# A change to a kernel

A Trainium2 kernel in Tile. Each change is traced through the code before it is run; then its result is given, and at the end why.

## The inputs

From the reference program:

~~~python
D_MODEL = 2048
BATCH = 1
SEQ = 256
DEPTH = 1
GLA_VALUE_WIDTH = D_MODEL // 2
GLA_HEADS = 4
GLA_DV = GLA_VALUE_WIDTH // GLA_HEADS
GLA_DK = GLA_DV // 2
GLA_KEY_WIDTH = GLA_HEADS * GLA_DK
GLA_GATE_RANK = 16
GLA_GATE_NORMALIZER = 16.0
HGRN_WIDTH = D_MODEL // 2
HGRN_EXPAND = 128
HGRN_HEADS = HGRN_WIDTH // HGRN_EXPAND
HGRN_DV = HGRN_WIDTH // HGRN_HEADS
CHUNK = 64
D_FF = 5504
EPS = 1e-6
SPLIT_SIZES = (
    GLA_KEY_WIDTH,
    GLA_KEY_WIDTH,
    GLA_VALUE_WIDTH,
    GLA_VALUE_WIDTH,
    GLA_GATE_RANK,
    HGRN_WIDTH,
    HGRN_WIDTH,
    HGRN_WIDTH,
    HGRN_WIDTH,
    D_MODEL,
    D_MODEL,
)
IN_WIDTH = 2 * GLA_KEY_WIDTH + 2 * GLA_VALUE_WIDTH + GLA_GATE_RANK + 4 * HGRN_WIDTH + 2 * D_MODEL
kernel_name = "hybrid_gla_hgrn2_macaron_sandwich"
_drawn_inputs = setup_inputs
def setup_inputs(seed: int = 0) -> dict:
    key = jax.random.key(seed)
    ks = jax.random.split(key, 24)
    def dense(k, shape, fan_in):
        return jax.random.normal(k, shape, jnp.float32) * (fan_in ** -0.5)
    def gain(k, shape):
        return 1.0 + 0.05 * jax.random.normal(k, shape, jnp.float32)
    return {
        "x": jax.random.normal(ks[0], (BATCH, SEQ, D_MODEL), jnp.float32),
        "ffn1_pre_norm": gain(ks[1], (DEPTH, D_MODEL)),
        "ffn1_w_gate": dense(ks[2], (DEPTH, D_MODEL, D_FF), D_MODEL),
        "ffn1_w_up": dense(ks[3], (DEPTH, D_MODEL, D_FF), D_MODEL),
        "ffn1_w_down": dense(ks[4], (DEPTH, D_FF, D_MODEL), D_FF),
        "ffn1_post_norm": gain(ks[5], (DEPTH, D_MODEL)),
        "mix_pre_norm": gain(ks[6], (DEPTH, D_MODEL)),
        "w_in": dense(ks[7], (DEPTH, D_MODEL, IN_WIDTH), D_MODEL),
        "gla_w_gk_up": dense(ks[8], (DEPTH, GLA_GATE_RANK, GLA_KEY_WIDTH), GLA_GATE_RANK),
        "gla_b_gk": 0.02 * jax.random.normal(ks[9], (DEPTH, GLA_KEY_WIDTH), jnp.float32),
        "gla_norm": gain(ks[10], (DEPTH, GLA_DV)),
        "hgrn_lb_logits": 0.1 * jax.random.normal(ks[11], (DEPTH + 1, HGRN_WIDTH), jnp.float32),
        "hgrn_norm": gain(ks[12], (DEPTH, HGRN_DV)),
        "w_branch_gla": dense(ks[13], (DEPTH, GLA_VALUE_WIDTH, D_MODEL), GLA_VALUE_WIDTH),
        "w_branch_hgrn": dense(ks[14], (DEPTH, HGRN_WIDTH, D_MODEL), HGRN_WIDTH),
        "b_branch_gates": 0.02 * jax.random.normal(ks[15], (DEPTH, 2, D_MODEL), jnp.float32),
        "w_out": dense(ks[16], (DEPTH, D_MODEL, D_MODEL), D_MODEL),
        "mix_post_norm": gain(ks[17], (DEPTH, D_MODEL)),
        "ffn2_pre_norm": gain(ks[18], (DEPTH, D_MODEL)),
        "ffn2_w_gate": dense(ks[19], (DEPTH, D_MODEL, D_FF), D_MODEL),
        "ffn2_w_up": dense(ks[20], (DEPTH, D_MODEL, D_FF), D_MODEL),
        "ffn2_w_down": dense(ks[21], (DEPTH, D_FF, D_MODEL), D_FF),
        "ffn2_post_norm": gain(ks[22], (DEPTH, D_MODEL)),
    }
def setup_inputs(seed=0):
    import zlib
    import numpy as np
    out = dict(_drawn_inputs(seed))
    spreads = {}
    factors = {'gla_b_gk': 8.0, 'hgrn_lb_logits': 8.0, 'b_branch_gates': 8.0, 'ffn2_post_norm': 3.583}
    for name, (base, spread) in spreads.items():
        noise = np.random.default_rng([zlib.crc32(name.encode()), seed]).standard_normal(out[name].shape)
        drawn = base * np.exp(spread * noise) if base else spread * noise
        out[name] = __import__('jax').numpy.asarray(drawn.astype(out[name].dtype))
    for name, factor in factors.items():
        out[name] = (out[name] * factor).astype(out[name].dtype)
    return out
~~~

## The kernel

This version passes the check below. Parts that the changes do not touch are left out, as marked.

~~~python
from contextlib import ExitStack
import concourse.bass as bass
import concourse.tile as tile
from concourse import mybir
from concourse._compat import with_exitstack
F32 = mybir.dt.float32
F32R = mybir.dt.float32r
BF16 = mybir.dt.bfloat16
U8 = mybir.dt.uint8
AF = mybir.ActivationFunctionType
ALU = mybir.AluOpType
AX = mybir.AxisListType
P = 128
D = 2048
NT = 2
KT = D // P
DFF = 5504
FKT = DFF // P
EPS = 1e-6
CB = 512
GATE_NORMALIZER = 16.0
LEVELS = (1, 2, 4, 8, 16, 32, 64)
TAIL = 4
LINE = 256
RW = -(-2 * (16 + CB) * 4 // LINE) * LINE // 4
STEPS = ((3, 2, 2, 2), (6, 2, 2, 2))
RING = 5
AHEAD = 3
SUMS = (1, 3, 4, 6)
O_GQ, O_GK, O_GV, O_GO, O_CODE = 0, 512, 1024, 2048, 3072
O_HQ, O_HF, O_HI, O_HO, O_ZG, O_ZH = 3088, 4112, 5136, 6160, 7184, 9232
class Side:
    def __init__(self):
        self.light, self.heavy, self.due = [], [], False
    def _step(self, queue, g):
        try:
            next(g)
        except StopIteration:
            queue.remove(g)
    def spawn(self, g):
        self.light.append(g)
        self._step(self.light, g)
    def pump(self):
        for g in list(self.light):
            self._step(self.light, g)
        self.due = len(self.heavy) < 2 or not self.due
        if self.due:
            for g in self.heavy[:2]:
                self._step(self.heavy, g)
    def flush(self):
        while self.light:
            for g in list(self.light):
                self._step(self.light, g)
    def until(self, ready):
        while not ready():
            self.pump()
@with_exitstack
def kernel_body(ctx: ExitStack, tc: tile.TileContext, a: dict, out: bass.AP):
    nc = tc.nc
    side = Side()
    const = ctx.enter_context(tc.tile_pool(name="const", bufs=1))
    hpool = ctx.enter_context(tc.tile_pool(name="hpool", bufs=1))
    tpool = ctx.enter_context(tc.tile_pool(name="tpool", bufs=1))
    ring = ctx.enter_context(tc.tile_pool(name="ring", bufs=RING))
    rows = ctx.enter_context(tc.tile_pool(name="rows", bufs=3))
    small = ctx.enter_context(tc.tile_pool(name="small", bufs=4))
    work = ctx.enter_context(tc.tile_pool(name="work", bufs=2))
    psum = ctx.enter_context(tc.tile_pool(name="psum", bufs=8, space=bass.MemoryType.PSUM))
    uid, last = [0], [None]
    def nm(s):
        uid[0] += 1
        return f"{s}_{uid[0]}"
    def ps_tile(s="ps"):
        return psum.tile([P, CB], F32, tag="ps", name=nm(s))
    h = [[hpool.tile([P, CB], F32, name=f"h{t}_{n}") for n in range(4)] for t in range(NT)]
    nhalf = const.tile([P, 4], F32, name="nhalf")
    nc.vector.memset(nhalf, -0.5)
    warm = const.tile([P, 1], F32, name="warm")
    wcol = const.tile([P, KT], F32, name="wcol")
    ident = const.tile([P, P], F32, name="ident")
    nc.scalar.dma_start(ident, a["c_ident"])
    small.tile([P, 32], F32, tag="fill", name="fill", bufs=1)
    def ring_alloc(w):
        hi, lo = [ring.tile([P, RW], F32R, tag=s, name=nm(s))[:, :2 * w]
                  .rearrange("p (i c) -> p i c", i=2) for s in ("whi", "wlo")]
        return [(hi, lo)]
    def wload(src: bass.AP, w: int, apart=False):
        raw = ring.tile([P, RW], F32, tag="raw", name=nm("raw"))[:, :2 * w].rearrange(
            "p (i c) -> p i c", i=2)
        for i in range(2) if apart else [slice(0, 2)]:
            nc.sync.dma_start(raw[:, i, :], src[:, i, :])
        return raw, apart
    def wchunk(src: bass.AP, w: int, alloc=ring_alloc, raw=None):
        raw, apart = raw or wload(src, w)
        parts = alloc(w)
        if len(parts) == 1:
            hi, lo = parts[0]
            for i in range(2) if apart else [slice(0, 2)]:
                split_into(hi[:, i, :], lo[:, i, :], raw[:, i, :])
            return [(hi[:, i, :], lo[:, i, :]) for i in range(2)]
        for i, (hi, lo) in enumerate(parts):
            split_into(hi, lo, raw[:, i, :])
        return parts
    def split_into(hi, lo, src):
        last[0] = nc.scalar.activation(hi, src, AF.Copy)
        nc.vector.tensor_tensor(lo, src, hi.bitcast(F32), op=ALU.subtract)
    def mm3(ps, x, w, start, stop):
        (xhi, xlo), (whi, wlo) = x, w
        nc.tensor.matmul(ps, lhsT=xhi, rhs=whi, start=start, stop=False)
        nc.tensor.matmul(ps, lhsT=xlo, rhs=whi, start=False, stop=False)
        nc.tensor.matmul(ps, lhsT=xhi, rhs=wlo, start=False, stop=stop)
    def gemm_block(w_dram, c0, w, lhs, nkt=KT, held=None, raws=(), ready=()):
        raws, ready = list(raws), list(ready)
        nb = -(-w // CB)
        pss = [[ps_tile(f"mm{t}") for _ in range(nb)] for t in range(NT)]
        def chunk(k0, alloc):
            if ready:
                return ready.pop(0)
            raw = raws.pop(0) if raws else None
            return wchunk(w_dram[k0 * P:(k0 + 2) * P, c0:c0 + w].rearrange("(k p) c -> p k c", p=P),
                          w, alloc, raw)
        def mm(t, k0, parts):
            for i, part in enumerate(parts):
                kt = k0 + i
                x = lhs(t, kt)
                for j, ps in enumerate(pss[t]):
                    sl = slice(j * (w // nb), (j + 1) * (w // nb))
                    mm3(ps[:, :w // nb], x, (part[0][:, sl], part[1][:, sl]),
                        kt == 0, kt == nkt - 1)
# ... lines 130 to 146 left out
    def operand_sums(x, new_part, out):
        yield
        n = len(SUMS)
        groups = [(slice(2 * u0, 2 * u1 + 1, 2 * (u1 - u0)), slice(g, g + 2))
                  for g, (u0, u1) in zip(range(0, n, 2), zip(SUMS[::2], SUMS[1::2]))]
        free = []
        def view():
            if not free:
                t = row_tile("sums")
                free.extend(t[:, i, :n * P].rearrange("p (k c) -> p k c", c=P) for i in range(3))
            return free.pop(0)
        ab = []
        for t in range(NT):
            for i in range(2):
                ab.append(view())
                for k, g in groups:
                    k = slice(k.start + i, k.stop + i, k.step)
                    nc.vector.tensor_tensor(ab[-1][:, g, :], x[0][t][:, k, :].bitcast(F32),
                                            x[1][t][:, k, :].bitcast(F32), op=ALU.add)
                yield
        a11, a12, a21, a22 = ab
        d, s2, s3, s4 = [view() for _ in range(4)]
        nc.vector.tensor_tensor(d, a22, a21, op=ALU.subtract)
        nc.vector.scalar_tensor_tensor(s2, d, -1.0, a11, op0=ALU.mult, op1=ALU.subtract)
        yield
        nc.vector.tensor_tensor(s3, a11, a21, op=ALU.subtract)
        nc.vector.tensor_tensor(s4, a12, s2, op=ALU.add)
        for name, s in (("d", d), ("s2", s2), ("s3", s3), ("s4", s4)):
            yield
            hi, lo = [new_part(i).rearrange("p i c -> p (i c)")[:, :n * P]
                      .rearrange("p (k c) -> p k c", c=P) for i in range(2)]
            split_into(hi, lo, s)
            out[name] = hi, lo
    def gemm_pair(ws, c0, w, lhs, sums, ready):
        c = [[ps_tile(f"c{t}{i}") for i in range(2)] for t in range(NT)]
        p = {}
        begun = set()
        nu = KT // 2
        def part(name, u):
            hi, lo = sums[name]
            i = SUMS.index(u)
            return hi[:, i, :], lo[:, i, :]
        def product(ps, x, wp, key, stop=False):
            mm3(ps[:, :w], x, wp, key not in begun, stop)
            begun.add(key)
        def block(i, kt):
            return ws[i][kt * P:(kt + 1) * P, c0:c0 + w]
        def load(i, k0, c0=c0, w=w):
            return wload(ws[i][k0 * P:(k0 + 2) * P, c0:c0 + w].rearrange("(k p) c -> p k c", p=P), w)
        def split(i, k0, c0=c0, w=w):
            return wchunk(None, w, raw=load(i, k0, c0, w))
        def add(o, x, y, op=ALU.add):
            nc.vector.tensor_tensor(o, x, y, op=op)
        for u in range(nu):
            k0 = 2 * u
            last_sum = u == SUMS[-1]
            if u not in SUMS:
                if u or not ready:
                    ready = [split(0, k0)] + ([split(1, k0)] if u == nu - 1 else [])
                if u == nu - 1:
                    p1, p5, p6, p7 = [p[s][:, :w] for s in ("p1", "p5", "p6", "p7")]
                    t0, t1 = row_tile("psum"), row_tile("psum")
                    r00, ru, r10 = [t0[:, i, :w] for i in range(3)]
                    r01, r11 = [t1[:, i, :w] for i in range(2)]
                    nc.scalar.copy(r00, p1)
                    add(ru, r00, p6)
                    add(r10, ru, p7)
                    add(t1[:, 0:2, :w], t0[:, 1:3, :w],
                        p5.unsqueeze(1).broadcast_to([P, 2, w]))
                for i in range(2):
                    parts = ready.pop(0) if ready else split(i, k0)
                    for t in range(NT):
                        for j in range(2):
                            product(c[t][i], lhs(t, k0 + j), parts[j], (t, i),
                                    u == nu - 1 and j == 1)
                    side.pump()
                continue
            ra, rb = [ring.tile([P, RW], F32, tag="raw", name=nm("raw"))[:, :2 * w]
                      .rearrange("p (i c) -> p i c", i=2) for _ in range(2)]
            wsum, hi, lo = [row_tile(n, d)[:, :, :w] for n, d in
                            (("wsum", F32), ("wsumh", F32R), ("wsuml", F32R))]
            nc.sync.dma_start(ra[:, 0, :], block(0, k0))
            nc.sync.dma_start(ra[:, 1, :], block(1, k0 + 1))
            for i in range(2):
                nc.sync.dma_start(wsum[:, i, :], block(1, k0))
                nc.gpsimd.dma_start(wsum[:, i, :], block(i, k0 + i), accum_op=ALU.add)
            nc.sync.dma_start(rb[:, 1, :], block(0, k0 + 1))
            first = wchunk(None, w, raw=(ra, False))
            add(rb[:, 0, :], wsum[:, 0, :], ra[:, 1, :])
            add(wsum[:, 2, :], rb[:, 0, :], rb[:, 1, :])
            second = wchunk(None, w, raw=(rb, False))
            split_into(hi, lo, wsum)
            third = [(hi[:, i, :], lo[:, i, :]) for i in range(3)]
            if not p:
                for name in ("p1", "p6", "p5", "p7"):
                    p[name] = ps_tile(name)
            product(p["p1"], lhs(0, k0), first[0], "p1", last_sum)
            product(c[0][1], part("s4", u), first[1], (0, 1))
            product(c[0][0], lhs(0, k0 + 1), second[1], (0, 0))
            side.pump()
            product(p["p6"], part("s2", u), second[0], "p6", last_sum)
            product(p["p5"], part("d", u), third[0], "p5", last_sum)
            product(p["p7"], part("s3", u), third[1], "p7", last_sum)
            product(c[1][0], lhs(1, k0 + 1), third[2], (1, 0))
            side.pump()
# ... lines 252 to 254 left out
        for (t, i), x, op in (((0, 0), r00, ALU.add), ((1, 0), r10, ALU.add),
                              ((0, 1), r01, ALU.subtract), ((1, 1), r11, ALU.subtract)):
            add(c[t][i][:, :w], c[t][i][:, :w], x, op)
        return *[[c[t][i] for t in range(NT)] for i in range(2)], ready
    def row_tile(s, dt=F32):
        return rows.tile([P, 3, CB], dt, tag="row", name=nm(s))
    def load_bcast(t, name, n, after):
        with tc.issue_after(after.ins):
            nc.scalar.dma_start(t, a[name][:, n * CB:(n + 1) * CB].broadcast_to([P, CB]))
    def rstd(ss, n, width, tag):
        v = small.tile([P, width], F32, tag=f"{tag}v", name=nm("v"))
        nc.gpsimd.tensor_scalar(v, ss, 1.0 / n, EPS, op0=ALU.mult, op1=ALU.add)
        r = small.tile([P, width], F32, tag=f"{tag}r", name=nm("r"))
        nc.gpsimd.tensor_tensor(r, v, nhalf[:, :width], op=ALU.pow)
        return r
    def transpose4(dst_ps, src, n=4):
        for i in range(n):
            nc.tensor.transpose(dst_ps[:, i * P:(i + 1) * P], src[:, i * P:(i + 1) * P], ident)
    def tiles4(x):
        return x.rearrange("p (k c) -> p k c", c=P)
    def new_xT():
        x = [None] * NT, [None] * NT, [0] * NT
        for t in range(NT):
            alloc_xT(x, t)
        return x
    def alloc_xT(x, t):
        for part, s in zip(x, ("xhi", "xlo")):
            part[t] = tpool.tile([P, KT, P], F32R, tag=f"{s}{t}", name=nm(f"{s}{t}"))
    def lhs_of(x):
        def lhs(t, kt):
            side.until(lambda: x[2][t] > kt)
            return x[0][t][:, kt, :], x[1][t][:, kt, :]
        return lhs
    def to_T(x, t, n, src):
        ps = ps_tile()
        transpose4(ps, src)
        sl = slice(4 * n, 4 * n + 4)
        split_into(x[0][t][:, sl, :], x[1][t][:, sl, :], tiles4(ps))
        x[2][t] = 4 * n + 4
    def rstd4(ss, scale, tag):
        c = 1.0 / (D * scale * scale)
        v = small.tile([P, 4], F32, tag=f"{tag}v", name=nm("v"))
        nc.gpsimd.tensor_tensor(v[:, 0:1], ss[:, 0:1], ss[:, 1:2], op=ALU.add)
        nc.gpsimd.tensor_tensor(v[:, 1:2], v[:, 0:1], ss[:, 2:3], op=ALU.add)
        nc.gpsimd.tensor_scalar(v[:, 2:3], v[:, 1:2], c, EPS / (scale * scale),
                                op0=ALU.mult, op1=ALU.add)
        nc.gpsimd.tensor_scalar(v[:, 3:4], ss[:, 3:4], c, v[:, 2:3], op0=ALU.mult, op1=ALU.add)
        r = small.tile([P, 1], F32, tag=f"{tag}r", name=nm("r"))
        nc.gpsimd.tensor_tensor(r, v[:, 3:4], nhalf[:, :1], op=ALU.pow)
        return r
    def square(src, ss, n):
        sq = work.tile([P, CB], BF16, tag="sq", name=nm("sq"), bufs=1)
        nc.scalar.activation(sq, src, AF.Square, accum_out=ss[:, n:n + 1])
    def first_norm(x, rs, wcol):
        ss = [small.tile([P, 4], F32, tag="ss2", name=nm("ss2")) for _ in range(NT)]
        def piece(t, n):
            ps = ps_tile()
            transpose4(ps, h[t][n])
            for k in range(4 * n, 4 * n + 4):
                hi, lo, src = x[0][t][:, k, :], x[1][t][:, k, :], ps[:, k % 4 * P:(k % 4 + 1) * P]
                w = wcol[:, k:k + 1]
                nc.scalar.activation(hi, src, AF.Copy, scale=w)
                nc.vector.scalar_tensor_tensor(lo, src, w, hi.bitcast(F32),
                                               op0=ALU.mult, op1=ALU.subtract)
            x[2][t] = 4 * n + 4
        def squares(*tns):
            for t, n in tns:
                square(h[t][n], ss[t], n)
# ... lines 323 to 339 left out
    def out_proj(w_dram, nkt, lhs, post, scale, pre, homes, following):
        acc = [[None] * 4 for _ in range(NT)]
        wpost, wpre, free = [], [], []
        nxt, rs, ready = ([None] * NT, [None] * NT, [0] * NT), [None, None], []
        def load(kt, hf, alloc=ring_alloc):
            return wchunk(w_dram[kt * P:(kt + 1) * P, hf * 1024:(hf + 1) * 1024]
                          .rearrange("p (n c) -> p n c", n=2), CB, alloc)
        def mm(t, n, kt, parts):
            if acc[t][n] is None:
                acc[t][n] = ps_tile(f"acc{t}{n}")
            mm3(acc[t][n], lhs(t, kt), parts[n % 2], kt == 0, kt == nkt - 1)
        order = [(kt, hf) for hf in range(2) for kt in range(2)]
        order += [(kt, hf) for kt in range(2, nkt - TAIL) for hf in range(2)]
        for i, (kt, hf) in enumerate(order):
# ... lines 354 to 358 left out
                        t3 = row_tile("row")
# ... lines 360 to 367 left out
        tail = [[(kt, load(kt, hf, homes[hf * TAIL + i]))
                 for i, kt in enumerate(range(nkt - TAIL, nkt))] for hf in range(2)]
        def finish(t, ss):
            r1 = rstd4(ss, scale, "n1")
            def settle(n):
                nc.vector.scalar_tensor_tensor(h[t][n], acc[t][n], r1, h[t][n],
                                               op0=ALU.mult, op1=ALU.add)
            if pre is None:
                for n in range(4):
                    settle(n)
                    eng = nc.sync if n % 2 else nc.scalar
                    eng.dma_start(out[t * P:(t + 1) * P, n * CB:(n + 1) * CB], h[t][n])
                return
            ss2 = small.tile([P, 4], F32, tag="ss2", name=nm("ss2"))
            alloc_xT(nxt, t)
            us = []
            def ahead(n):
                settle(n)
                u = work.tile([P, CB], F32, tag="tmp", name=nm("u"), bufs=3)
                nc.vector.tensor_tensor(u, h[t][n], wpre[n], op=ALU.mult)
                us.append(u)
            ahead(0)
            ahead(1)
            for n, steps in enumerate(STEPS[t]):
                for _ in range(steps):
                    yield
                to_T(nxt, t, n, us[n])
                if n < 2:
                    ahead(n + 2)
                else:
                    for m in (2 * n - 4, 2 * n - 3):
                        square(h[t][m], ss2, m)
            rs[t] = rstd4(ss2, 1.0, f"n2{t}")
        for t in range(NT):
            ss = small.tile([P, 4], F32, tag="ss", name=nm("ss"))
# ... lines 403 to 412 left out
            side.spawn(finish(t, ss))
        return nxt, rs, ready
    def ffn(pre, x, rs, post, pre_next, begin=None, ready=(), following=None):
        with ExitStack() as fctx:
            fwork = fctx.enter_context(tc.tile_pool(name=nm("fwork"), bufs=2, reuse_waits="tile"))
            fpool = fctx.enter_context(tc.tile_pool(name=nm("fpool"), bufs=1, reuse_waits="tile"))
            raws = begin() if begin else ()
            def held(w):
                hi, lo = [fpool.tile([P, 2, w], F32R, tag="hT", name=nm("held"), bufs=11)
                          for _ in range(2)]
                return [(hi, lo)]
            xl = lhs_of(x)
            hT, sums = [], {}
            def new_part(i):
                s = ("hkhi", "hklo")[i]
                return fwork.tile([P, 2, NT * P], F32R, tag=s, name=nm(s), bufs=4)
            def finish(t, f0, w, u, s):
                hn = fwork.tile([P, CB], F32, tag="hn", name=nm("hn"))
                nc.vector.scalar_tensor_tensor(hn[:, :w], u[:, :w], rs[t], s[:, :w],
                                               op0=ALU.mult, op1=ALU.mult)
                yield
                tp = ps_tile()
                transpose4(tp, hn, w // P)
                nc.scalar.activation(hT[f0 // CB][:, :w // P, t * P:(t + 1) * P],
                                     tiles4(tp[:, :w]), AF.Copy)
            for f0 in range(0, DFF, CB):
# ... lines 439 to 447 left out
                for t in range(NT):
                    st = fwork.tile([P, CB], F32, tag="silu", name=nm("silu"))
# ... lines 450 to 454 left out
                hT.append(fpool.tile([P, 4, NT * P], F32, tag="hT", name=nm("hT"), bufs=11))
                for t in range(NT):
                    side.spawn(finish(t, f0, w, u[t], s[t]))
            parts = {}
            def lhs(t, kt):
                g2 = kt // 2
                if g2 not in parts:
                    n = min(2, FKT - g2 * 2)
                    hi, lo = new_part(0), new_part(1)
                    c = g2 % 2 * 2
                    split_into(hi[:, :n, :], lo[:, :n, :], hT[g2 // 2][:, c:c + n, :])
                    parts[g2] = hi, lo
                hi, lo = parts[g2]
                return hi[:, kt % 2, t * P:(t + 1) * P], lo[:, kt % 2, t * P:(t + 1) * P]
            def in_x(i):
                def alloc(w):
                    s = ("xhi1", "xlo1")[i]
                    t = tpool.tile([P, KT, P], F32R, tag=s, name=nm("held"))
                    v = t.rearrange("p k c -> p (k c)").rearrange("p (s i c) -> p s i c", s=2, i=2)
                    return [(v[:, 0], v[:, 1])]
                return alloc
            homes = [in_x(0), in_x(1)] + [ring_alloc] * 2 + [held] * 4
            return out_proj(a[pre + "_w_down"], FKT, lhs, post, 0.5, pre_next, homes, following)
    def mixer(x, rs, ready, following):
        xl = lhs_of(x)
        w_in = a["w_in"]
        with ExitStack() as mctx:
            mp = mctx.enter_context(tc.tile_pool(name="mp", bufs=1, reuse_waits="tile"))
            mp.tile([P, 56], F32, name="mfill")
            b2 = mctx.enter_context(tc.tile_pool(name="b2", bufs=1, reuse_waits="tile"))
            oT, state = {}, {}
            def blk(s, dt=F32):
                return b2.tile([P, CB], dt, tag="b", name=nm(s), bufs=30)
            def held(w):
                return [(blk("held", F32R), blk("held", F32R)) for _ in range(2)]
            q = gemm_block(w_in, O_GQ, CB, xl, held=held, ready=ready)
            diag = mp.tile([P, P], U8, name="diag")
# ... lines 492 to 496 left out
            masks = mp.tile([P, masked, 4, 64], U8, name="masks")
# ... lines 498 to 506 left out
            lb = mp.tile([P, 8], F32, name="lb")
            lc = mp.tile([P, 8], F32, name="lc")
            lm = mp.tile([P, 8], F32, name="lm")
# ... lines 510 to 520 left out
            gnorm = mp.tile([P, 256], F32, name="gnorm")
            nc.scalar.dma_start(gnorm, a["gla_norm"].broadcast_to([P, 256]))
            hnorm = mp.tile([P, P], F32, name="hnorm")
            nc.scalar.dma_start(hnorm, a["hgrn_norm"].broadcast_to([P, P]))
            gk = mp.tile([17, CB], F32, name="gk")
# ... lines 526 to 528 left out
            for t in range(NT):
                r = mp.tile([P, 1], F32, name=f"rq{t}")
                nc.vector.tensor_scalar_mul(r, rs[t], float(P) ** -0.5)
                rq.append(r)
            def transposed(src, dst):
                yield
                tp = ps_tile()
                transpose4(tp, src)
                nc.scalar.copy(dst, tp)
            def scaled(ps, sc, s):
                dst = blk(s)
                nc.scalar.activation(dst, ps, AF.Copy, scale=sc)
                return dst
            def silu(ps, r, sg):
                nc.scalar.activation(sg, ps, AF.Sigmoid, scale=r)
                nc.vector.scalar_tensor_tensor(sg, ps, r, sg, op0=ALU.mult, op1=ALU.mult)
                return sg
            def gate(ps, r, normw, width, s):
                sg = silu(ps, r, blk(s))
                v = sg.rearrange("p (h c) -> p h c", c=width)
                nc.vector.tensor_tensor(
                    v, v, normw.unsqueeze(1).broadcast_to([P, CB // width, width]), op=ALU.mult)
                return sg
            def spawn_T(srcs, s):
                dsts = []
                for src in srcs:
                    dsts.append(blk(s))
                    side.spawn(transposed(src, dsts[-1]))
                return dsts
            def attention(t, qT, kT, fT, vs, gates, dv, br, b0):
# ... lines 559 to 571 left out
                    def halves(x):
                        v = x.rearrange("p (b s c) -> p b s c", s=2, c=c)
                        return v[:, :, 0, :], v[:, :, 1, :]
# ... lines 575 to 621 left out
                for b in range(nb):
# ... lines 623 to 644 left out
                    ss = small.tile([P, hpb], F32, tag="oss", name=nm("oss"))
# ... lines 646 to 662 left out
            def o_lhs(br):
                def lhs(t, kt):
                    hi, lo = oT[br, t, kt // 4]
                    return hi[:, kt % 4, :], lo[:, kt % 4, :]
                return lhs
            def branch_gate(off, row, n):
                bt = blk("bg")
                nc.scalar.dma_start(
                    bt, a["b_branch_gates"][row:row + 1, n * CB:(n + 1) * CB].broadcast_to([P, CB]))
                z = gemm_block(w_in, off + n * CB, CB, xl)
                sz = []
                for t in range(NT):
                    s = blk("sz")
                    nc.vector.scalar_tensor_tensor(s, z[t], rs[t], bt, op0=ALU.mult, op1=ALU.add)
                    nc.scalar.activation(s, s, AF.Sigmoid)
                    sz.append(s)
                return sz
# ... lines 680 to 778 left out
            def merge(t, n, b):
                s, m = szs[n][t], ms[n][t]
                nc.vector.tensor_tensor(s, b, s, op=ALU.mult)
                nc.vector.tensor_tensor(m, m, s, op=ALU.add)
                yield
                to_T(mT, t, n, m)
# ... lines 785 to 792 left out
    wrow = work.tile([P, CB], F32, tag="tmp", name="wrow", bufs=3)[:KT, :P]
    nc.scalar.dma_start(wrow, a["ffn1_pre_norm"][0].rearrange("(k p) -> k p", p=P))
    x, rs = new_xT(), [None, None]
    def begin():
        raws = []
        def load_h(*ns):
            for n in ns:
                for t in range(NT):
                    nc.sync.dma_start(h[t][n], a["x"][t * P:(t + 1) * P, n * CB:(n + 1) * CB])
        def load_w(*cs):
            for c in cs:
                raws.append(wload(a["ffn1_w_gate"][2 * c * P:2 * (c + 1) * P, :CB]
                                  .rearrange("(k p) c -> p k c", p=P), CB, apart=c == 0))
# ... lines 806 to 812 left out
        idle = work.tile([P, CB], F32R, tag="tmp", name="idle", bufs=3)
        nc.gpsimd.memset(idle.bitcast(F32), 0.0)
        ps = ps_tile()
        for _ in range(7):
# ... lines 817 to 822 left out
    def first_of(w_dram, c0):
        def chunk(i):
            return wchunk(w_dram[2 * i * P:2 * (i + 1) * P, c0:c0 + CB]
                          .rearrange("(k p) c -> p k c", p=P), CB)
        return chunk
    x, rs, ready = ffn("ffn1", x, rs, "ffn1_post_norm", "mix_pre_norm", begin,
                       following=first_of(a["w_in"], O_GQ))
    x, rs, ready = mixer(x, rs, ready, first_of(a["ffn2_w_gate"], 0))
    ffn("ffn2", x, rs, "ffn2_post_norm", None, ready=ready)
    side.flush()
_ROWS = ["ffn1_pre_norm", "ffn1_post_norm", "mix_pre_norm", "gla_b_gk", "gla_norm", "hgrn_norm",
         "mix_post_norm", "ffn2_pre_norm", "ffn2_post_norm", "hgrn_lb_logits"]
_MATS = ["x", "ffn1_w_gate", "ffn1_w_up", "ffn1_w_down", "w_in", "gla_w_gk_up", "w_branch_gla",
         "w_branch_hgrn", "b_branch_gates", "w_out", "ffn2_w_gate", "ffn2_w_up", "ffn2_w_down"]
def _constants():
    import numpy as np
    i = np.arange(P)
    masks = []
    for c in [c for c in LEVELS if c < 32]:
        right = i[i % (2 * c) >= c]
        masks.append(np.equal.outer(i // (2 * c), right // (2 * c)) & (i % (2 * c) < c)[:, None])
    return {"c_ident": np.eye(P, dtype=np.float32), "c_masks": np.stack(masks).astype(np.float32)}
def kernel(**inputs):
# ... lines 846 to 858 left out
    for name, v in given.items():
        arrays[f"in_{name}_dram"] = v
        args[name] = nc.dram_tensor(f"in_{name}_dram", v.shape, _mybir.dt.from_np(v.dtype),
                                    kind="ExternalInput").ap()
    shape = tuple(inputs["x"].shape)
    o = nc.dram_tensor("out_0_dram", shape[1:], _mybir.dt.from_np(_np.dtype("float32")),
# ... lines 865 to 870 left out
~~~

## The check

Each version is built for the chip and then run in the instruction-level simulator with its race detector on. The run must end, and the outputs must be finite and agree with the reference within bounds. A version can fail by a data race, a semaphore race, a deadlock, NaN or inf, wrong values, a read of memory that it has not written, or a refusal by the build. The simulator fills memory that was never written with NaN and refuses most reads of bytes that still belong to an earlier tile. Tile gives a tile its slot at its first write; tiles of one tag take their slots in the order in which the code first writes them, while other ready work may be reordered; a deadlock over slots is found when the kernel is built.

## Change 1, to the kernel above

~~~diff
--- before.py
+++ after.py
@@ -26,7 +26,9 @@
 STEPS = ((3, 2, 2, 2), (6, 2, 2, 2))
 RING = 5
 AHEAD = 3
-SUMS = (1, 3, 4, 6)
+SUMS = (2, 4, 6)
+DSUMS = (3, 7, 11, 15)
+DTAIL = 7
 O_GQ, O_GK, O_GV, O_GO, O_CODE = 0, 512, 1024, 2048, 3072
 O_HQ, O_HF, O_HI, O_HO, O_ZG, O_ZH = 3088, 4112, 5136, 6160, 7184, 9232
 class Side:
@@ -144,11 +146,14 @@
                 side.pump()
             side.flush()
         return pss if nb > 1 else [ps[0] for ps in pss]
+    def four_sums(a11, a12, a21, a22, d, s2, s3, s4):
+        nc.vector.tensor_tensor(d, a22, a21, op=ALU.subtract)
+        nc.vector.scalar_tensor_tensor(s2, d, -1.0, a11, op0=ALU.mult, op1=ALU.subtract)
+        nc.vector.tensor_tensor(s3, a11, a21, op=ALU.subtract)
+        nc.vector.tensor_tensor(s4, a12, s2, op=ALU.add)
     def operand_sums(x, new_part, out):
         yield
         n = len(SUMS)
-        groups = [(slice(2 * u0, 2 * u1 + 1, 2 * (u1 - u0)), slice(g, g + 2))
-                  for g, (u0, u1) in zip(range(0, n, 2), zip(SUMS[::2], SUMS[1::2]))]
         free = []
         def view():
             if not free:
@@ -159,103 +164,108 @@
         for t in range(NT):
             for i in range(2):
                 ab.append(view())
-                for k, g in groups:
-                    k = slice(k.start + i, k.stop + i, k.step)
-                    nc.vector.tensor_tensor(ab[-1][:, g, :], x[0][t][:, k, :].bitcast(F32),
-                                            x[1][t][:, k, :].bitcast(F32), op=ALU.add)
+                k = slice(2 * SUMS[0] + i, None, 2 * (SUMS[1] - SUMS[0]))
+                nc.vector.tensor_tensor(ab[-1], x[0][t][:, k, :].bitcast(F32),
+                                        x[1][t][:, k, :].bitcast(F32), op=ALU.add)
                 yield
         a11, a12, a21, a22 = ab
         d, s2, s3, s4 = [view() for _ in range(4)]
-        nc.vector.tensor_tensor(d, a22, a21, op=ALU.subtract)
-        nc.vector.scalar_tensor_tensor(s2, d, -1.0, a11, op0=ALU.mult, op1=ALU.subtract)
-        yield
-        nc.vector.tensor_tensor(s3, a11, a21, op=ALU.subtract)
-        nc.vector.tensor_tensor(s4, a12, s2, op=ALU.add)
+        four_sums(a11, a12, a21, a22, d, s2, s3, s4)
         for name, s in (("d", d), ("s2", s2), ("s3", s3), ("s4", s4)):
             yield
             hi, lo = [new_part(i).rearrange("p i c -> p (i c)")[:, :n * P]
                       .rearrange("p (k c) -> p k c", c=P) for i in range(2)]
             split_into(hi, lo, s)
             out[name] = hi, lo
+    def add(o, x, y, op=ALU.add):
+        nc.vector.tensor_tensor(o, x, y, op=op)
+    class Blocks:
+        def __init__(self, block, w, lhs, part):
+            self.block, self.w, self.lhs, self.part = block, w, lhs, part
+            self.c = [[ps_tile(f"c{t}{i}") for i in range(2)] for t in range(NT)]
+            self.p, self.begun = {}, set()
+        def product(self, key, x, wp, stop=False):
+            ps = self.p[key] if key in self.p else self.c[key[0]][key[1]]
+            mm3(ps[:, :self.w], x, wp, key not in self.begun, stop)
+            self.begun.add(key)
+        def plain(self, kts, t, i, parts, stop=False):
+            for kt, wp in zip(kts, parts):
+                self.product((t, i), self.lhs(t, kt), wp, stop and kt == kts[-1])
+        def seven(self, u, last):
+            w, k0 = self.w, 2 * u
+            ra, rb = [ring.tile([P, RW], F32, tag="raw", name=nm("raw"))[:, :2 * w]
+                      .rearrange("p (i c) -> p i c", i=2) for _ in range(2)]
+            wsum, hi, lo = [row_tile(n, d)[:, :, :w] for n, d in
+                            (("wsum", F32), ("wsumh", F32R), ("wsuml", F32R))]
+            nc.sync.dma_start(ra[:, 0, :], self.block(0, k0))
+            nc.sync.dma_start(ra[:, 1, :], self.block(1, k0 + 1))
+            nc.sync.dma_start(rb[:, 0, :], self.block(1, k0))
+            nc.sync.dma_start(rb[:, 1, :], self.block(0, k0 + 1))
+            first = wchunk(None, w, raw=(ra, False))
+            add(wsum[:, 0:2, :], ra, rb[:, 0:1, :].broadcast_to([P, 2, w]))
+            add(rb[:, 0, :], wsum[:, 0, :], ra[:, 1, :])
+            add(wsum[:, 2, :], rb[:, 0, :], rb[:, 1, :])
+            second = wchunk(None, w, raw=(rb, False))
+            split_into(hi, lo, wsum)
+            third = [(hi[:, i, :], lo[:, i, :]) for i in range(3)]
+            if not self.p:
+                for name in ("p1", "p6", "p5", "p7"):
+                    self.p[name] = ps_tile(name)
+            self.product("p1", self.lhs(0, k0), first[0], last)
+            self.product((0, 1), self.part("s4", u), first[1])
+            self.product((0, 0), self.lhs(0, k0 + 1), second[1])
+            side.pump()
+            self.product("p6", self.part("s2", u), second[0], last)
+            self.product("p5", self.part("d", u), third[0], last)
+            self.product("p7", self.part("s3", u), third[1], last)
+            self.product((1, 0), self.lhs(1, k0 + 1), third[2])
+            side.pump()
+        def share(self):
+            w = self.w
+            p1, p5, p6, p7 = [self.p[s][:, :w] for s in ("p1", "p5", "p6", "p7")]
+            t0, t1 = row_tile("psum"), row_tile("psum")
+            r00, ru, r10 = [t0[:, i, :w] for i in range(3)]
+            nc.scalar.copy(r00, p1)
+            add(ru, r00, p6)
+            add(r10, ru, p7)
+            add(t1[:, 0:2, :w], t0[:, 1:3, :w], p5.unsqueeze(1).broadcast_to([P, 2, w]))
+            self.spare = t1[:, 2, :]
+            self.r = {(0, 0): (r00, ALU.add), (1, 0): (r10, ALU.add),
+                      (0, 1): (t1[:, 0, :w], ALU.subtract), (1, 1): (t1[:, 1, :w], ALU.subtract)}
+        def close(self, t, i):
+            c = self.c[t][i][:, :self.w]
+            add(c, c, *self.r[t, i])
     def gemm_pair(ws, c0, w, lhs, sums, ready):
-        c = [[ps_tile(f"c{t}{i}") for i in range(2)] for t in range(NT)]
-        p = {}
-        begun = set()
         nu = KT // 2
         def part(name, u):
             hi, lo = sums[name]
             i = SUMS.index(u)
             return hi[:, i, :], lo[:, i, :]
-        def product(ps, x, wp, key, stop=False):
-            mm3(ps[:, :w], x, wp, key not in begun, stop)
-            begun.add(key)
-        def block(i, kt):
-            return ws[i][kt * P:(kt + 1) * P, c0:c0 + w]
-        def load(i, k0, c0=c0, w=w):
-            return wload(ws[i][k0 * P:(k0 + 2) * P, c0:c0 + w].rearrange("(k p) c -> p k c", p=P), w)
+        b = Blocks(lambda i, kt: ws[i][kt * P:(kt + 1) * P, c0:c0 + w], w, lhs, part)
         def split(i, k0, c0=c0, w=w):
-            return wchunk(None, w, raw=load(i, k0, c0, w))
-        def add(o, x, y, op=ALU.add):
-            nc.vector.tensor_tensor(o, x, y, op=op)
+            raw = wload(ws[i][k0 * P:(k0 + 2) * P, c0:c0 + w].rearrange("(k p) c -> p k c", p=P), w)
+            return wchunk(None, w, raw=raw)
         for u in range(nu):
             k0 = 2 * u
-            last_sum = u == SUMS[-1]
-            if u not in SUMS:
-                if u or not ready:
-                    ready = [split(0, k0)] + ([split(1, k0)] if u == nu - 1 else [])
-                if u == nu - 1:
-                    p1, p5, p6, p7 = [p[s][:, :w] for s in ("p1", "p5", "p6", "p7")]
-                    t0, t1 = row_tile("psum"), row_tile("psum")
-                    r00, ru, r10 = [t0[:, i, :w] for i in range(3)]
-                    r01, r11 = [t1[:, i, :w] for i in range(2)]
-                    nc.scalar.copy(r00, p1)
-                    add(ru, r00, p6)
-                    add(r10, ru, p7)
-                    add(t1[:, 0:2, :w], t0[:, 1:3, :w],
-                        p5.unsqueeze(1).broadcast_to([P, 2, w]))
-                for i in range(2):
-                    parts = ready.pop(0) if ready else split(i, k0)
-                    for t in range(NT):
-                        for j in range(2):
-                            product(c[t][i], lhs(t, k0 + j), parts[j], (t, i),
-                                    u == nu - 1 and j == 1)
-                    side.pump()
+            if u in SUMS:
+                b.seven(u, u == SUMS[-1])
                 continue
-            ra, rb = [ring.tile([P, RW], F32, tag="raw", name=nm("raw"))[:, :2 * w]
-                      .rearrange("p (i c) -> p i c", i=2) for _ in range(2)]
-            wsum, hi, lo = [row_tile(n, d)[:, :, :w] for n, d in
-                            (("wsum", F32), ("wsumh", F32R), ("wsuml", F32R))]
-            nc.sync.dma_start(ra[:, 0, :], block(0, k0))
-            nc.sync.dma_start(ra[:, 1, :], block(1, k0 + 1))
+            if u or not ready:
+                ready = [split(0, k0)] + ([split(1, k0)] if u == nu - 1 else [])
+            if u == nu - 1:
+                b.share()
             for i in range(2):
-                nc.sync.dma_start(wsum[:, i, :], block(1, k0))
-                nc.gpsimd.dma_start(wsum[:, i, :], block(i, k0 + i), accum_op=ALU.add)
-            nc.sync.dma_start(rb[:, 1, :], block(0, k0 + 1))
-            first = wchunk(None, w, raw=(ra, False))
-            add(rb[:, 0, :], wsum[:, 0, :], ra[:, 1, :])
-            add(wsum[:, 2, :], rb[:, 0, :], rb[:, 1, :])
-            second = wchunk(None, w, raw=(rb, False))
-            split_into(hi, lo, wsum)
-            third = [(hi[:, i, :], lo[:, i, :]) for i in range(3)]
-            if not p:
-                for name in ("p1", "p6", "p5", "p7"):
-                    p[name] = ps_tile(name)
-            product(p["p1"], lhs(0, k0), first[0], "p1", last_sum)
-            product(c[0][1], part("s4", u), first[1], (0, 1))
-            product(c[0][0], lhs(0, k0 + 1), second[1], (0, 0))
-            side.pump()
-            product(p["p6"], part("s2", u), second[0], "p6", last_sum)
-            product(p["p5"], part("d", u), third[0], "p5", last_sum)
-            product(p["p7"], part("s3", u), third[1], "p7", last_sum)
-            product(c[1][0], lhs(1, k0 + 1), third[2], (1, 0))
-            side.pump()
+                parts = ready.pop(0) if ready else split(i, k0)
+                for t in range(NT):
+                    b.plain((k0, k0 + 1), t, i, parts, u == nu - 1)
+                side.pump()
         c1 = c0 + w
         if c1 < DFF:
             ready = [split(i, 0, c1, min(CB, DFF - c1)) for i in range(2)]
-        for (t, i), x, op in (((0, 0), r00, ALU.add), ((1, 0), r10, ALU.add),
-                              ((0, 1), r01, ALU.subtract), ((1, 1), r11, ALU.subtract)):
-            add(c[t][i][:, :w], c[t][i][:, :w], x, op)
-        return *[[c[t][i] for t in range(NT)] for i in range(2)], ready
+        for i in range(2):
+            for t in range(NT):
+                b.close(t, i)
+        return *[[b.c[t][i] for t in range(NT)] for i in range(2)], ready
     def row_tile(s, dt=F32):
         return rows.tile([P, 3, CB], dt, tag="row", name=nm(s))
     def load_bcast(t, name, n, after):
@@ -337,6 +347,37 @@
         squares((0, 3), (1, 3))
         for t in range(NT):
             rs[t] = rstd4(ss[t], 1.0, f"n2{t}")
+    def settled(t, acc, ss, scale, pre, wpre, nxt, rs):
+        r1 = rstd4(ss, scale, "n1")
+        def settle(n):
+            nc.vector.scalar_tensor_tensor(h[t][n], acc[t][n], r1, h[t][n],
+                                           op0=ALU.mult, op1=ALU.add)
+        if pre is None:
+            for n in range(4):
+                settle(n)
+                eng = nc.sync if n % 2 else nc.scalar
+                eng.dma_start(out[t * P:(t + 1) * P, n * CB:(n + 1) * CB], h[t][n])
+            return
+        ss2 = small.tile([P, 4], F32, tag="ss2", name=nm("ss2"))
+        alloc_xT(nxt, t)
+        us = []
+        def ahead(n):
+            settle(n)
+            u = work.tile([P, CB], F32, tag="tmp", name=nm("u"), bufs=3)
+            nc.vector.tensor_tensor(u, h[t][n], wpre[n], op=ALU.mult)
+            us.append(u)
+        ahead(0)
+        ahead(1)
+        for n, steps in enumerate(STEPS[t]):
+            for _ in range(steps):
+                yield
+            to_T(nxt, t, n, us[n])
+            if n < 2:
+                ahead(n + 2)
+            else:
+                for m in (2 * n - 4, 2 * n - 3):
+                    square(h[t][m], ss2, m)
+        rs[t] = rstd4(ss2, 1.0, f"n2{t}")
     def out_proj(w_dram, nkt, lhs, post, scale, pre, homes, following):
         acc = [[None] * 4 for _ in range(NT)]
         wpost, wpre, free = [], [], []
@@ -367,37 +408,6 @@
                 side.flush()
         tail = [[(kt, load(kt, hf, homes[hf * TAIL + i]))
                  for i, kt in enumerate(range(nkt - TAIL, nkt))] for hf in range(2)]
-        def finish(t, ss):
-            r1 = rstd4(ss, scale, "n1")
-            def settle(n):
-                nc.vector.scalar_tensor_tensor(h[t][n], acc[t][n], r1, h[t][n],
-                                               op0=ALU.mult, op1=ALU.add)
-            if pre is None:
-                for n in range(4):
-                    settle(n)
-                    eng = nc.sync if n % 2 else nc.scalar
-                    eng.dma_start(out[t * P:(t + 1) * P, n * CB:(n + 1) * CB], h[t][n])
-                return
-            ss2 = small.tile([P, 4], F32, tag="ss2", name=nm("ss2"))
-            alloc_xT(nxt, t)
-            us = []
-            def ahead(n):
-                settle(n)
-                u = work.tile([P, CB], F32, tag="tmp", name=nm("u"), bufs=3)
-                nc.vector.tensor_tensor(u, h[t][n], wpre[n], op=ALU.mult)
-                us.append(u)
-            ahead(0)
-            ahead(1)
-            for n, steps in enumerate(STEPS[t]):
-                for _ in range(steps):
-                    yield
-                to_T(nxt, t, n, us[n])
-                if n < 2:
-                    ahead(n + 2)
-                else:
-                    for m in (2 * n - 4, 2 * n - 3):
-                        square(h[t][m], ss2, m)
-            rs[t] = rstd4(ss2, 1.0, f"n2{t}")
         for t in range(NT):
             ss = small.tile([P, 4], F32, tag="ss", name=nm("ss"))
             for n in range(4):
@@ -410,7 +420,85 @@
                 if following is not None and t == 0 and n < AHEAD:
                     ready.append(following(n))
                 side.pump()
-            side.spawn(finish(t, ss))
+            side.spawn(settled(t, acc, ss, scale, pre, wpre, nxt, rs))
+        return nxt, rs, ready
+    def down_proj(w_dram, nkt, lhs, sums_of, post, pre, wpost, ys, homes, following):
+        acc = [[None] * 4 for _ in range(NT)]
+        wpre = []
+        nxt, rs, ready = ([None] * NT, [None] * NT, [0] * NT), [None, None], []
+        ss = [small.tile([P, 4], F32, tag="ss", name=nm("ss")) for _ in range(NT)]
+        parts = {}
+        def part(name, u):
+            hi, lo = parts[u]
+            i = ("d", "s2", "s3", "s4").index(name)
+            return hi[:, i, :], lo[:, i, :]
+        def split(hf, kt, alloc=ring_alloc):
+            return wchunk(w_dram[kt * P:(kt + 1) * P, hf * 1024:(hf + 1) * 1024]
+                          .rearrange("p (n c) -> p n c", n=2), CB, alloc)
+        def weigh(t, n):
+            square(acc[t][n], ss[t], n)
+            o = acc[t][n]
+            if n < 2:
+                o = ys()
+            nc.vector.tensor_tensor(o, acc[t][n], wpost[n], op=ALU.mult)
+            acc[t][n] = o
+        ahead = []
+        for hf in range(2):
+            lhs_h = lhs()
+            b = Blocks(lambda i, kt: w_dram[kt * P:(kt + 1) * P,
+                                            (2 * hf + i) * CB:(2 * hf + i + 1) * CB],
+                       CB, lhs_h, part)
+            n = nkt - DTAIL if hf else nkt
+            kt = 0
+            while kt < n:
+                u = kt // 2
+                if not hf and u + 1 in DSUMS:
+                    parts[u + 1] = sums_of(u + 1)
+                if u in DSUMS:
+                    b.seven(u, u == DSUMS[-1])
+                    kt += 2
+                    continue
+                chunk = ahead.pop(0) if ahead else split(hf, kt)
+                if kt == 2 * DSUMS[-1] + 2:
+                    ahead = [split(hf, kt + 1)]
+                    b.share()
+                if not hf and kt in (8, 9, 10, 11):
+                    load_bcast(wpost[kt - 8], post, kt - 8, last[0])
+                if hf and pre is not None and kt == 2 * DSUMS[-1] + 3:
+                    t3 = row_tile("row")
+                    wpre += [t3[:, j, :] for j in range(3)] + [b.spare]
+                    for j in range(4):
+                        nc.gpsimd.dma_start(
+                            wpre[j], a[pre][:, j * CB:(j + 1) * CB].broadcast_to([P, CB]))
+                for t in range(NT):
+                    for i in range(2):
+                        b.plain((kt,), t, i, chunk[i:i + 1], kt == nkt - 1)
+                if not hf and kt == 1:
+                    side.flush()
+                kt += 1
+            if not hf:
+                ahead = [split(1, kt) for kt in range(2)]
+                for t in range(NT):
+                    for i in range(2):
+                        b.close(t, i)
+                        acc[t][i] = b.c[t][i]
+                        weigh(t, i)
+        tail = [(kt, split(1, kt, homes[i])) for i, kt in enumerate(range(nkt - DTAIL, nkt))]
+        for t in range(NT):
+            for n in (2, 3):
+                for i, (kt, chunk) in enumerate(tail):
+                    b.plain((kt,), t, n - 2, chunk[n - 2:n - 1], kt == nkt - 1)
+                    if i % 2:
+                        side.pump()
+                    if following is not None and t == 0 and i == 3 * (n - 2):
+                        ready.append(following(len(ready)))
+                b.close(t, n - 2)
+                acc[t][n] = b.c[t][n - 2]
+                weigh(t, n)
+                if following is not None and (t, n) == (0, 2):
+                    ready.append(following(len(ready)))
+                side.pump()
+            side.spawn(settled(t, acc, ss[t], 0.5, pre, wpre, nxt, rs))
         return nxt, rs, ready
     def ffn(pre, x, rs, post, pre_next, begin=None, ready=(), following=None):
         with ExitStack() as fctx:
@@ -455,26 +543,45 @@
                 hT.append(fpool.tile([P, 4, NT * P], F32, tag="hT", name=nm("hT"), bufs=11))
                 for t in range(NT):
                     side.spawn(finish(t, f0, w, u[t], s[t]))
-            parts = {}
-            def lhs(t, kt):
-                g2 = kt // 2
-                if g2 not in parts:
-                    n = min(2, FKT - g2 * 2)
-                    hi, lo = new_part(0), new_part(1)
-                    c = g2 % 2 * 2
-                    split_into(hi[:, :n, :], lo[:, :n, :], hT[g2 // 2][:, c:c + n, :])
-                    parts[g2] = hi, lo
-                hi, lo = parts[g2]
-                return hi[:, kt % 2, t * P:(t + 1) * P], lo[:, kt % 2, t * P:(t + 1) * P]
-            def in_x(i):
-                def alloc(w):
-                    s = ("xhi1", "xlo1")[i]
-                    t = tpool.tile([P, KT, P], F32R, tag=s, name=nm("held"))
-                    v = t.rearrange("p k c -> p (k c)").rearrange("p (s i c) -> p s i c", s=2, i=2)
-                    return [(v[:, 0], v[:, 1])]
-                return alloc
-            homes = [in_x(0), in_x(1)] + [ring_alloc] * 2 + [held] * 4
-            return out_proj(a[pre + "_w_down"], FKT, lhs, post, 0.5, pre_next, homes, following)
+            def lhs():
+                parts = {}
+                def get(t, kt):
+                    g2 = kt // 2
+                    if g2 not in parts:
+                        n = min(2, FKT - g2 * 2)
+                        hi, lo = new_part(0), new_part(1)
+                        c = g2 % 2 * 2
+                        split_into(hi[:, :n, :], lo[:, :n, :], hT[g2 // 2][:, c:c + n, :])
+                        parts[g2] = hi, lo
+                    hi, lo = parts[g2]
+                    return hi[:, kt % 2, t * P:(t + 1) * P], lo[:, kt % 2, t * P:(t + 1) * P]
+                return get
+            def in_x(s, dt):
+                return tpool.tile([P, 4, CB], dt, tag=s, name=nm("held"))
+            wpost = in_x("xlo1", F32)
+            def sums_of(u):
+                v = hT[u // 2][:, u % 2 * 2:u % 2 * 2 + 2, :]
+                f = row_tile("sums")[:, 0, :]
+                four_sums(v[:, 0, :P], v[:, 1, :P], v[:, 0, P:], v[:, 1, P:],
+                          *[f[:, k * P:(k + 1) * P] for k in range(4)])
+                j = DSUMS.index(u)
+                if j < 3:
+                    home = in_x(("xhi0", "xlo0", "xhi1")[j], F32R)
+                    hi, lo = home[:, 0, :], home[:, 1, :]
+                else:
+                    hi, lo = [work.tile([P, CB], F32R, tag="tmp", name=nm("sums"), bufs=3)
+                              for _ in range(2)]
+                split_into(hi, lo, f)
+                return tiles4(hi), tiles4(lo)
+            def held_x(w):
+                v = in_x("xhi1", F32R)
+                return [(v[:, 0:2, :], v[:, 2:4, :])]
+            ytags = ["hn", "hn", "silu", "silu"]
+            def ys():
+                return fwork.tile([P, CB], F32, tag=ytags.pop(), name=nm("y"))
+            return down_proj(a[pre + "_w_down"], FKT, lhs, sums_of, post, pre_next,
+                             [wpost[:, n, :] for n in range(4)], ys,
+                             [held_x] + [ring_alloc] * 2 + [held] * 4, following)
     def mixer(x, rs, ready, following):
         xl = lhs_of(x)
         w_in = a["w_in"]
~~~

### Trace

1. Hunks in order.
- Constants: SUMS=(2,4,6); new DSUMS and DTAIL.
- `four_sums` and `operand_sums`: "row" views, tags hkhi/hklo.
- `Blocks`: tags raw, whi, wlo, row; PSUM tag ps. An accumulating DMA is replaced by a VectorE add.
- `gemm_pair` is rebuilt on `Blocks`.
- `settled` replaces the nested `finish`.
- `down_proj`: two column passes; tags xhi0, xlo0, xhi1, xlo1, tmp, hT, hn, silu, row.
- `ffn`: new allocators.

2. `operand_sums`. `slice(2 * SUMS[0] + i, None, 2 * (SUMS[1] - SUMS[0]))` is slice(4+i, None, 4) over KT=16. That gives 4,8,12 or 5,9,13: three blocks against a view of n*P=384, or [P,3,128]. Indices u=2,4,6 match kt 4,8,12. Eight views need three row tiles of three. `new_part` gives 512 columns, 384 used; four names take four of four slots per tag. Shapes agree.

3. `seven`. Call B11=`block(0,k0)`, B12=`block(1,k0)`, B21=`block(0,k0+1)`, B22=`block(1,k0+1)`. The old wsum[i] was B12+B11 and B12+B22. The new one is `add(wsum[:, 0:2, :], ra, rb[:, 0:1, :].broadcast_to([P, 2, w]))`: the same two, all SBUF fp32. Then rb[0] is overwritten with B11+B12+B22. Does this destroy B12 early? Its only reader is the preceding add, a write-after-read that Tile tracks. `second` reads rb after the overwrite, as p6 needs.

4. Algebra. C01 = s4·B22 − (p1+p6+p5), with s2=A21−A22−A11 and s4=A12+s2, reduces to A11B12+A12B22. C10 = A22(B11+B12+B22+B21)+p1+p6+p7 reduces to A21B11+A22B21. C11 minus all four p products adds A21B12+A22B22. `close` passes `add(c, c, *self.r[t, i])`, so the result is c±r. Each VectorE op in `share` and `close` has one PSUM input, within the Trainium skill's PSUM limit of one such tensor input.

5. `gemm_pair` trips. u=0 uses ready; u=1 splits; u=2 runs seven and gives p its banks; u=6 stops p; u=7 calls `share` and then plain with stop at kt 15. Banks: c 4 + p 4 = 8. The previous block's transposes come at u=0's pumps, before p is written. `sums` was needed at u=1 before and is needed at u=2 now, so no later deadline is missed. Where it is spawned is in left-out lines.

6. `down_proj` pass 0, nkt=43. kt=0,1 plain, then `side.flush()` writes hT[10]. At kt=4, u+1=3 is in DSUMS, so `sums_of(3)` runs. At kt=5, u is again 2: does it run twice? Yes. The second call takes a new tile of the one-slot tag xhi0; the first has only its writer and its own subtraction as accessors, so it is released. The work is duplicated, and `parts[3]` names the second tile. kt=6: seven, kt becomes 8. kt=8..11 fill wpost, and u=4,5 are plain, so all four are reached. kt=12,13 give sums 7 (xlo0); 20,21 give 11 (xhi1); 28,29 give 15 in tmp: four tiles through three slots, the first two being unread by then. kt=30 is the last seven; kt=32 shares; kt=33 pops `ahead`; kt=42 stops.

7. Operands of the sums. u=3: `hT[1][:, 2:4, :]` is kt 6,7, and the halves :P and P: are t=0,1, so a11,a12,a21,a22 are in `four_sums` order. The names ("d","s2","s3","s4") match the four columns of f. Parts are F32R [128,128] operands, each written by `split_into`.

8. Between passes. c 0,1 are closed, squared and weighted into `ys()` tiles: silu twice, hn twice, two slots each. c banks are then free; pass 1 needs 4+4. The fwork pool closes when `ffn` returns: is a y tile read after that? `settled` performs `ahead(0)` and `ahead(1)` before its first yield, and those are the only reads of y. With pre None all four settle at once. Columns 2 and 3 stay in PSUM.

9. Pass 1. n=36; `ahead` supplies kt=0,1. Sums in xhi0, xlo0, xhi1 and tmp are read again at u=3,7,11,15. Does anything overwrite them first? alloc_xT, `held_x` and the u tiles all come after u=15. Row tiles: at kt=32, t0 and t1; at kt=33, t3: three of three, and no row request follows before the closes. `b.spare` is t1[:,2,:], filled by DMA before `settled` reads wpre[3].

10. Tail, kt 36..42: seven homes for DTAIL=7. `held` takes 4·2=8 hT slots. The tail splits, traced after these writes, still need hT[9] and hT[10]; would eight slots starve them? hT[0..8] have had their last reader by kt=35 (g2=17 is in hT[8]), so nine of eleven are free. Each held tile is [P,2,512] fp32, 4 KiB, equal to [P,4,256]. `held_x` takes xhi1, free after u=11. Ring: 2 tail + 3 from `following` (i=0, after n=2, i=3) = 5 = RING.

11. Tail operands: g2=18..21 need four hkhi and four hklo pairs across all four (t,n) groups: exactly bufs=4. g2=21 has n=1 and reads hT[10] block 2, written since w=384 gives three blocks. tmp: t=0's generator has had 8 pumps when t=1 spawns, leaving u3 live; plus two is three of three, and u3 is freed at the next pump, before t=1's `ahead(2)`. Banks: c 4 plus transposes, p released.

12. xlo1: wpost is last read at weigh(1,3); nxt's t=1 halves are first written in `to_T` afterwards. xhi1's held chunk is last read by t=1 products, also earlier. No new tag or larger tile appears, so space does not grow.

13. Left-out lines of `out_proj` and `ffn` still call `settled`-era names only where printed; nothing printed leaves a removed name in use. The DMA accumulation's removal leaves its data dependences on ordinary adds.

14. Weighing. No printed line yields a fault. The riskiest new access is the eight `held` tiles written in hT slots while hT[9] and hT[10] await their splits; `n = nkt - DTAIL if hf else nkt`, with 36 a multiple of four, closes it by retiring hT[0..8] first. Remaining doubt lies in left-out lines and in the rounding of the extra sums. The forecast is a pass.

Verdict before the run: it passes the check (chance of passing: 83 in 100).

### Result

The version passed the check. It also gave the right result on a Trainium2 chip.

## Why change 1 passed

A near version deadlocked:

~~~text
DeadlockException: Deadlock detected!
Tile held_898_4320 (needed by I-4326, InstActivation from kernel.py::107) is waiting for a slot of tag 'xhi0' of pool 'tpool' (bufs=1); all of that tag's slots are held by held_864_4172.
Tile whi_937_4503 (needed by I-4505, InstActivation from kernel.py::107) is waiting for a slot of tag 'whi' of pool 'ring' (bufs=5); all of that tag's slots are held by whi_914_4386, whi_916_4393, whi_921_4426, whi_926_4448, whi_931_4474.
Tile hkhi_963_4620 (needed by I-4622, InstActivation from kernel.py::107) is waiting for a slot of tag 'hkhi' of pool 'fwork_5' (bufs=4); all of that tag's slots are held by hkhi_923_4430, hkhi_933_4478, hkhi_948_4541, hkhi_953_4572.
[cut]
~~~

From that version to this one (the hunks that bear on the fault; 5 others are left out):

~~~diff
--- before.py
+++ after.py
@@ -28,5 +28,5 @@
 AHEAD = 3
 SUMS = (2, 4, 6)
-DSUMS = (3, 6, 9, 12, 15)
+DSUMS = (3, 7, 11, 15)
 DTAIL = 7
 O_GQ, O_GK, O_GV, O_GO, O_CODE = 0, 512, 1024, 2048, 3072
@@ -562,17 +560,18 @@
                 return tpool.tile([P, 4, CB], dt, tag=s, name=nm("held"))
             wpost = in_x("xlo1", F32)
-            places = []
             def sums_of(u):
-                if not places:
-                    v = in_x(("xhi0", "xlo0", "xhi1")[DSUMS.index(u) // 2], F32R)
-                    places.extend((v[:, j, :], v[:, j + 1, :]) for j in (0, 2))
                 v = hT[u // 2][:, u % 2 * 2:u % 2 * 2 + 2, :]
-                s = work.tile([P, CB], F32, tag="tmp", name=nm("sums"), bufs=3)
-                sv = tiles4(s)
+                f = row_tile("sums")[:, 0, :]
                 four_sums(v[:, 0, :P], v[:, 1, :P], v[:, 0, P:], v[:, 1, P:],
-                          *[sv[:, i, :] for i in range(4)])
-                hi, lo = [tiles4(x) for x in places.pop(0)]
-                split_into(hi, lo, sv)
-                return hi, lo
+                          *[f[:, k * P:(k + 1) * P] for k in range(4)])
+                j = DSUMS.index(u)
+                if j < 3:
+                    home = in_x(("xhi0", "xlo0", "xhi1")[j], F32R)
+                    hi, lo = home[:, 0, :], home[:, 1, :]
+                else:
+                    hi, lo = [work.tile([P, CB], F32R, tag="tmp", name=nm("sums"), bufs=3)
+                              for _ in range(2)]
+                split_into(hi, lo, f)
+                return tiles4(hi), tiles4(lo)
             def held_x(w):
                 v = in_x("xhi1", F32R)
~~~

`if not hf and u + 1 in DSUMS:` sits in a loop that advances plain blocks by one `kt`, so every entry is built twice: `sums_of(3)` at kt=4 and 5, 7 at 12 and 13, 11 at 20 and 21, 15 at 28 and 29. The passing version tolerates this because `home = in_x(("xhi0", "xlo0", "xhi1")[j], F32R)` gives each entry its own one-slot tag and takes a fresh tile per call. The discarded first tile has no accessor after its own split, so it is released. The fourth entry uses tag tmp, where the same holds for its first pair.

The near version packed two entries per tile through `places`, choosing the tag by `DSUMS.index(u) // 2`. The two calls for 3 used up both places of one xhi0 tile. The call for 6 at kt=10 found `places` empty, and index 1 // 2 asked for xhi0 again, while `parts[3]` still had a read due in pass 1. That fits held_898 waiting on held_864. If the near version's loop and `seven` are as printed here, the `nm` calls made from the tile taken at kt=4 up to the one taken at kt=10 number 34, which is the distance from 864 to 898, so the two names belong to entries 3 and 6. The whi and hkhi waits are likely its consequences. The deciding rule comes from the code (`bufs=1`, repeated call) and the message: a slot stays held until its tile's last accessor.

The trace in hindsight. The forecast was right. Step 6 decided it: it saw the second call at kt=5 and that the first tile "has only its writer and its own subtraction as accessors, so it is released". Steps 9 and 10 then placed every overwrite of xhi0, xlo0, xhi1 and tmp after the last `seven`. Recounted and correct: seven homes, eight `held` slots against nine retired hT tiles, five ring pairs, eight pumps before t=1 spawns. Step 13 rested partly on left-out lines. The result settles step 14's doubts about left-out lines and rounding for this input. Step 14 ranked the hT slots as riskiest; the near run shows the xhi0 home was a place that really broke.

To carry over. When a helper that takes a tile or a place from a list is called under a condition on `kt // 2`, count its calls per `kt`, then check that a repeated call leaves no later-read tile holding a one-slot tag that the next entry needs.
